# A change to a kernel

A Trainium2 kernel in raw Bass for eight cores. Each change is traced through the code before it is run; then its result is given, and at the end why.

## The inputs

From the reference program:

~~~python
D_MODEL = 1024
BATCH = 8
SEQ = 2048
DEPTH = 2
CHUNK = 64
Q_BLOCK = 128
N_A = DEPTH // 2
N_B = DEPTH - N_A
CONV_W = 3
N_HEADS = 8
QK_NOPE = 128
QK_ROPE = 64
V_HEAD = 128
Q_LORA = 384
KV_LORA = 256
D_FF = 2816
ROPE_THETA = 10000.0
EPS = 1e-6
NEG_INF = -1e30
MAX_POS_OFFSET = 8192
kernel_name = 'yoco_shortconv_mla_convffn'
def setup_inputs(seed: int = 0) -> dict:
    key = jax.random.key(seed)
    ks = jax.random.split(key, 32)
    f32 = jnp.float32
    resid = (2 * DEPTH) ** -0.5
    def w(k, shape, fan_in, extra=1.0):
        return jax.random.normal(k, shape, f32) * (fan_in ** -0.5) * extra
    def gain(k, shape):
        return 1.0 + 0.02 * jax.random.normal(k, shape, f32)
    x = jax.random.normal(ks[0], (BATCH, SEQ, D_MODEL), f32)
    offsets = jax.random.randint(ks[1], (BATCH, 1), 0, MAX_POS_OFFSET, dtype=jnp.int32)
    positions = offsets + jnp.arange(SEQ, dtype=jnp.int32)[None, :]
    return {
        'x': x,
        'positions': positions,
        'attn_norm': gain(ks[2], (DEPTH, D_MODEL)),
        'ffn_norm': gain(ks[3], (DEPTH, D_MODEL)),
        'final_norm': gain(ks[4], (D_MODEL,)),
        'sc_w_in': w(ks[5], (N_A, D_MODEL, 3 * D_MODEL), D_MODEL),
        'sc_conv_w': w(ks[6], (N_A, CONV_W, D_MODEL), CONV_W),
        'sc_w_out': w(ks[7], (N_A, D_MODEL, D_MODEL), D_MODEL, resid),
        'kv_in_norm': gain(ks[8], (D_MODEL,)),
        'w_dkv': w(ks[9], (D_MODEL, KV_LORA), D_MODEL),
        'kv_latent_norm': gain(ks[10], (KV_LORA,)),
        'w_kr': w(ks[11], (D_MODEL, QK_ROPE), D_MODEL),
        'w_uk': w(ks[12], (KV_LORA, N_HEADS * QK_NOPE), KV_LORA),
        'w_uv': w(ks[13], (KV_LORA, N_HEADS * V_HEAD), KV_LORA),
        'w_dq': w(ks[14], (N_B, D_MODEL, Q_LORA), D_MODEL),
        'q_latent_norm': gain(ks[15], (N_B, Q_LORA)),
        'w_uq': w(ks[16], (N_B, Q_LORA, N_HEADS * (QK_NOPE + QK_ROPE)), Q_LORA),
        'w_o': w(ks[17], (N_B, N_HEADS * V_HEAD, D_MODEL), N_HEADS * V_HEAD, resid),
        'ffn_w_up': w(ks[18], (DEPTH, D_MODEL, 2 * D_FF), D_MODEL),
        'ffn_conv_w': w(ks[19], (DEPTH, CONV_W, D_FF), CONV_W),
        'ffn_conv_b': 0.02 * jax.random.normal(ks[20], (DEPTH, D_FF), f32),
        'ffn_w_down': w(ks[21], (DEPTH, D_FF, D_MODEL), D_FF, resid),
    }
~~~

## The kernel

This version passes the check below. Parts that the changes do not touch are left out, as marked.

~~~python
import contextlib
import math
import numpy as np
import concourse.bass as bass
import concourse.mybir as mybir
from concourse.bass_utils import run_bass_kernel_spmd
F32 = mybir.dt.float32
BF16 = mybir.dt.bfloat16
I32 = mybir.dt.int32
ALU = mybir.AluOpType
AF = mybir.ActivationFunctionType
S = 2048
D = 1024
NTT = 4
TT = 512
DFF = 2816
NHC = 22
GRP = 4
NHEAD = 8
EPS = 1e-6
SCALE = 192.0 ** -0.5
TWO_PI = 2.0 * math.pi
PI_LIM = 3.1415925
K = 1024
VW = 130
HSLOT = 12 * K + 16 * VW * 2
C_ATTN = 0
C_FFN = 16
C_FINAL = 32
C_KVIN = 40
C_KVLAT = 48
C_QLAT = 50
# ... lines 33 to 35 left out
C_INVF = 256
C_SIGN = 257
C_BIAS = 258
C_NCOL = 264
GROUPS = [(g0, min(g0 + GRP, NHC)) for g0 in range(0, NHC, GRP)]
# ... lines 41 to 46 left out
        self.after = {}
    def up(self, event, by=1):
        self.value += by
        assert event not in self.after, event
        self.after[event] = self.value
        return self.sem, by
    def at(self, event):
        return self.sem, (0 if self.known is None else self.known[event])
# ... lines 55 to 58 left out
    def wait_ge(self, sem, value):
        if value > self.seen.get(sem.name, 0):
            self.q.wait_ge(sem, value)
            self.seen[sem.name] = value
class Banks:
    def __init__(self):
        self.bank = {}
        self.before = {}
# ... lines 67 to 76 left out
    def take(self, name, product):
        r = self.rings[name]
        b = r[0][r[1] % len(r[0])]
        r[1] += 1
# ... lines 81 to 94 stand in the diff
    for name, ids in (("mb", range(6)), ("nb", (6, 7)), ("s", (0, 1, 2)), ("o", (3, 4, 5)), ("m7", (6, 7))):
        bk.ring(name, ids)
    ring = {"main": "mb"}
    def put(*some):
        for st in some:
            kind = st[0]
            if kind == "sqm":
                if st[2] == 0:
                    bk.take("mb" if st[1][0] in ("lq", "lk") else "nb", ("norm", st[1]))
            elif kind in ("unit", "oc", "up", "down", "lat", "kr", "krj"):
                bk.take("mb", st)
            elif kind in ("qx", "qn", "kn", "qp", "vh"):
                bk.take(ring["main"], st)
            elif kind == "score":
                bk.take("s", st)
            elif kind == "pv" and st[3] == 0:
                bk.take("o", ("o",) + st[1:3] + (0,))
                bk.take("o", ("o",) + st[1:3] + (1,))
            steps.append(st)
    def fill(lists, i):
# ... lines 115 to 150 stand in the diff
            unit(j, tt, f[j])
    for j in range(4):
# ... lines 153 to 158 stand in the diff
            unit(j, tt)
        if j + 2 < 8:
            put(("win", j + 2))
# ... lines 162 to 168 stand in the diff
        def up(j, tt, downs=()):
            put(("up", l, j, tt, 0))
            if opening:
                put(*opening.pop(0))
            put(("up", l, j, tt, 1))
            if opening:
                put(*opening.pop(0))
            put(("taps", l, j, tt))
            while lag:
                put(lag.pop(0))
            silu, gate = ("silu", l, j, tt), ("gate", l, j, tt)
            if downs:
                put(silu, *downs)
                put(gate)
            else:
                lag.extend((silu, gate))
            for _ in range(2):
                if fillers:
                    put(fillers.pop(0))
        put(("dn", l, 0), ("dn", l, 1))
        for gi in range(LASTG + 1):
# ... lines 190 to 195 stand in the diff
            per = len(todo) // ((g1 - g0) * NTT)
            order = [(j, tt) for j in range(g0, g1) for tt in range(NTT)]
            if gi == 0:
# ... lines 199 to 208 left out
            if 0 < gi < LASTG:
                put(("dn", l, gi + 1))
        put(*fillers)
        put(*lag)
# ... lines 213 to 219 stand in the diff
            fill(beside, i)
        put(("kr", tt), ("table", tt))
        fill(beside, 5)
        q, k = ("lq", tt), ("lk", tt)
        return [[("sq", q, 0, 2)], [("sq", q, 2, 1), ("sqm", q, 0, 2), ("krj", tt)],
                [("sq", k, 0, 2), ("sqm", q, 2, 1)], [("fin", q), ("sqm", k, 0, 2)],
# ... lines 226 to 237 stand in the diff
        pair, out = (hd + 1) // 2, []
        for tt in range(NTT):
            some = [(kind, hd, tt) for kind in ("qn", "kn", "vh")]
            if pair < NHEAD // 2 and tt // 2 == (hd + 1) % 2:
                some = [("qx", pair, tt)] + some[:2] + [("qp", pair, tt)] + some[2:]
# ... lines 243 to 251 left out
        return [(kind, 0, tt) for kind in ("qx", "qn", "kn", "qp", "vh")]
    put(("blank", 0))
    for i, p in enumerate([(kind, 0, 0) for kind in ("qx", "qn", "kn", "vh")]):
# ... lines 255 to 261 stand in the diff
            first.setdefault(i, []).append(p)
    first[28] = [("wa", "uq", 2), ("wa", "qr", 2)]
    blocks = [(hd, qt, kb) for hd in range(NHEAD) for qt in range(NTT) for kb in range(4 * qt + 4)]
# ... lines 265 to 269 left out
    for i, (hd, qt, kb) in enumerate(blocks):
# ... lines 271 to 287 left out
        if kb == 4 * qt + 1:
            put(("even", hd, qt, 0))
        elif kb == 4 * qt + 3:
            put(("even", hd, qt, 1))
# ... lines 292 to 316 stand in the diff
    steps, bk = plan()
    def dram(name, shape, dt, kind="ExternalInput"):
        return nc.dram_tensor(name, shape, dt, kind=kind).ap()
    xT_d = dram("xT", [NTT, 128, 8 * TT], F32)
# ... lines 321 to 328 left out
    wkr_d = dram("w_kr", [128, 8 * 128], F32)
    wuk_d = dram("w_uk", [128, 2 * 1024], F32)
    wuv_d = dram("w_uv", [128, 2 * 1024], F32)
    wdq_d = dram("w_dq", [128, 8 * 384], F32)
# ... lines 333 to 338 stand in the diff
            def __init__(self, name, nbytes):
                h = stack.enter_context(nc.sbuf_tensor("sb_" + name, [128, nbytes // 2], BF16))
                self.view = {BF16: h[:, :], F32: h[:, :].bitcast(F32), I32: h[:, :].bitcast(I32)}
            def at(self, off, n, dt=BF16, p0=0, p1=128):
                sz = 2 if dt == BF16 else 4
                return self.view[dt][p0:p1, off // sz: off // sz + n]
        hbuf = Mem("h", 64 * K)
        A = Mem("A", 32 * K)
        B = Mem("B", 2 * HSLOT + 2 * VW)
        W1 = Mem("W1", 4 * K)
        W2 = Mem("W2", 12 * K)
        W3 = Mem("W3", 12 * K)
        W4 = Mem("W4", 16 * K)
        Dg = Mem("Dg", 512 + 8 * K)
        E = Mem("E", 18 * K)
        cst = Mem("cst", 4 * C_NCOL)
        cb = Mem("cb", 1024)
# ... lines 356 to 361 stand in the diff
            signals[name] = sig
            return sig
        signals = {}
        pe_done = signal("pe_done")
        act_done = signal("act_done")
        dve_done = signal("dve_done")
        pool_done = signal("pool_done")
        cst_in, cb_in, pos_in = signal("cst_in"), signal("cb_in"), signal("pos_in")
        x_in = [signal("x0_in_%d" % i) for i in range(4)] + [signal("x%d_in" % t) for t in range(1, NTT)]
        win_in = [signal("win_in_%d" % i) for i in range(4)]
# ... lines 372 to 377 left out
        wqr_in = [signal("wqr_in_%d" % i) for i in range(2)]
        sin_moved = [signal("sin_moved_%d" % t) for t in range(NTT)]
        cos_moved = [signal("cos_moved_%d" % t) for t in range(NTT)]
        kr_moved = signal("kr_moved")
# ... lines 382 to 387 stand in the diff
        ones = cb.at(0, 128)
        Jm = cb.at(256, 128)
        ident = cb.at(512, 128)
        swap = cb.at(768, 128)
        def bank(product, lo=0, hi=TT, p0=0, p1=128):
            return banks[bk.bank[product]][p0:p1, lo:hi]
        def H(c, tt, n=1):
            return hbuf.at((tt * 8 + c) * 2 * K, n * TT, F32)
        def As(c, tt):
            return A.at((tt * 8 + c) * K, TT)
# ... lines 398 to 402 left out
        def panel(oc):
            return W4.at(oc * 2 * K, 1024)
        def up_slot(j):
            return W3.at((j % 3) * 4 * K, 2048)
        def dn_slot(gi):
            g0, g1 = GROUPS[gi]
            return W4.at((gi % 2) * 8 * K, (g1 - g0) * 1024).rearrange("p (j n) -> p j n", j=g1 - g0)
        def ab(j, tt):
            return Bs(((j // GRP) % 2) * 4 + j % GRP, tt)
# ... lines 412 to 435 left out
        def ckv(c, tt):
            return Dg.at((c * 4 + tt) * K, TT)
        def cq(c, tt):
            return W3.at((c * 4 + tt) * K, TT)
        def kr(tt, p1=128):
            return W2.at(8 * K + tt * K, TT, BF16, 0, p1)
        def raw(tt, c, n=1):
            return (E.at(c * 2 * K, n * TT, F32), B.at(HSLOT + 2 * c * K, n * TT, F32))[tt % 2]
# ... lines 444 to 447 left out
        def values_first(hd):
            at = (hd % 2) * HSLOT // 2 + 4 * K
            v = B.view[BF16]
            return bass.AP(v.tensor, v.offset + at, [list(v.ap[0]), [HSLOT - at, 2], [1, 129]])
        def flat_out(hd, qt, qb=0, n=4):
            return E.at((8, 9, 14, 15)[qt] * K + qb * 256, n * 128)
        def pt(i):
# ... lines 455 to 469 stand in the diff
                sq_no[st] = len(sq_no)
        sq_of = {i: st for st, i in sq_no.items()}
        def sq_slot(st):
            return sq.at((sq_no[st] % 2) * 2 * K, st[3] * TT)
# ... lines 474 to 477 left out
        for st in steps:
# ... lines 479 to 481 left out
        for st in exp_no:
# ... lines 483 to 487 left out
        def tensor(q):
# ... lines 489 to 492 left out
            for st in steps:
                kind = st[0]
                if kind == "sqm":
                    _, nm, c0, n = st
# ... lines 497 to 500 left out
                    pe.wait_ge(*act_done.at(("sq",) + st[1:]))
                    for i in range(n):
                        ins = q.matmul(bank(product), ones, sq_slot(("sq",) + st[1:])[:, i * TT:(i + 1) * TT],
                                       start=(c0 + i == 0), stop=(c0 + i == N_CHUNKS.get(nm[0], 8) - 1))
                    ins.then_inc(*pe_done.up(st))
                elif kind == "unit":
                    _, j, tt, gi = st
                    slot, w = win_slot(j)
# ... lines 509 to 525 stand in the diff
                            src = Bs(k, tt)
# ... lines 527 to 534 stand in the diff
                    wv = up_slot(j).rearrange("p (k t n) -> p k t n", k=8, t=2)
# ... lines 536 to 542 stand in the diff
                    if kind == "down":
                        _, l, gi, tt, oc = st
                        gis = (gi,)
                    else:
                        _, which, oc, tt = st
                        l = int(which[-1])
                        gis = (LASTG - 1, LASTG)
                    bank_free(st)
                    todo = [(gi, j) for gi in gis for j in range(*GROUPS[gi])]
# ... lines 552 to 558 stand in the diff
                    tt = st[1]
                    bank_free(st)
                    pe.wait_ge(*pool_done.at(("fold", "kr" if kind == "kr" else "dq" if st[2] >= 2 else "dkv", 7)))
                    for k in range(8):
                        if kind == "kr":
                            w = wkr[:, k, :]
                        elif st[2] >= 2:
# ... lines 566 to 572 stand in the diff
                    bank_free(st)
                    pe.wait_ge(*dve_done.at(("read", ("kr", st[1]))))
                    q.matmul(bank(st), Jm, RTk, start=True, stop=True).then_inc(*pe_done.up(st))
                elif kind == "qp":
                    bank_free(st)
                    pe.wait_ge(*dve_done.at(("read", ("qx",) + st[1:])))
                    q.matmul(bank(st), swap, qsin(st[2]), start=True, stop=True).then_inc(*pe_done.up(st))
                elif kind in ("qx", "qn"):
                    _, which, tt = st
                    if kind == "qn":
                        wq = wuq_slot(which)
                        pe.wait_ge(*wuq_in[which % 2].at(which))
                    else:
                        wq = wqr_slot(which)
                        pe.wait_ge(*wqr_in[which % 2].at(which))
                    bank_free(st)
                    for k in range(3):
                        pe.wait_ge(*dve_done.at(("sc", ("lq", tt), k)))
                        ins = q.matmul(bank(st), wq[:, k, :], cq(k, tt), start=(k == 0), stop=(k == 2))
                    ins.then_inc(*pe_done.up(st))
                elif kind == "kn":
                    _, hd, tt = st
                    pe.wait_ge(*wuk_in.at("w_uk"))
                    bank_free(st)
                    for k in range(2):
                        pe.wait_ge(*dve_done.at(("sc", ("lk", tt), k)))
                        ins = q.matmul(bank(st), wukv[:, k, hd * 128:(hd + 1) * 128], ckv(k, tt),
# ... lines 600 to 627 left out
                elif kind == "pv":
                    _, hd, qt, kb = st
# ... lines 630 to 632 left out
                    for qb in range(c0 // 128, 4):
# ... lines 634 to 638 left out
                        if kb == 0 and qb % 2 == 0:
                            ins = q.matmul(bank(o, 0, 258), p, values_first(hd), start=True, stop=False)
                        else:
                            ins = q.matmul(bank(o, lo, lo + 129), p, values(hd)[:, kb, 0:129], start=False,
                                           stop=(qb % 2 == 1 and kb == 4 * qt + qb))
                    ins.then_inc(*pe_done.up(st))
        def scalar(q):
            act = Engine(q)
            for st in steps:
                kind = st[0]
                if kind == "sq":
                    _, nm, c0, n = st
# ... lines 651 to 665 stand in the diff
                    last = [s_ for s_ in sq_no if s_[1] == nm][-1]
                    before = fin_before.get(st)
                    act.wait_ge(*pe_done.at(("sqm",) + last[1:]))
                    act.wait_ge(*dve_done.at("eps"))
                    if before is not None:
                        act.wait_ge(*dve_done.at(("sc", before, N_CHUNKS.get(before[0], 8) - 1)))
                    q.activation(out=ninv(nm), in_=bank(("norm", nm)), func=AF.Ln, bias=ccol_eps,
# ... lines 673 to 678 stand in the diff
                    if conv_no[st] >= 2:
                        act.wait_ge(*dve_done.at(("read", ("unit",) + conv_of[conv_no[st] - 2][1:] + (1,))))
                    act.wait_ge(*pe_done.at(g))
                    q.copy(out=E.at((conv_no[st] % 2) * 2 * K, TT, F32), in_=bank(g)).then_inc(*act_done.up(("read", g)))
                elif kind == "taps":
                    _, l, j, tt = st
# ... lines 685 to 688 left out
                    q.copy(out=Dg.at(512 + tt * 2 * K, TT, F32), in_=bank(g)).then_inc(*act_done.up(("read", g)))
                elif kind == "silu":
                    _, l, j, tt = st
                    i = taps_no[("taps", l, j, tt)]
                    if i >= 2:
                        act.wait_ge(*dve_done.at(("read", ("up",) + taps_of[i - 2][1:] + (1,))))
# ... lines 695 to 697 left out
                elif kind == "sin":
                    for tt in range(NTT):
                        act.wait_ge(*dve_done.at(("rot", tt, 8)))
                        q.activation(out=T0(tt), in_=T0(tt), func=AF.Sin, bias=ccol(C_BIAS),
                                     scale=ccol(C_SIGN)).then_inc(*act_done.up(("sin", tt)))
                elif kind == "lat":
                    _, tt, c = st
# ... lines 705 to 734 left out
        for st in steps:
# ... lines 736 to 740 left out
        for st in steps:
# ... lines 742 to 748 left out
        def vector(q):
# ... lines 750 to 752 left out
            q.memset(ccol_eps, EPS).then_inc(*dve_done.up("eps"))
            def add_to_h(product, oc, tt):
                dve.wait_ge(*pe_done.at(product))
                if ("h", oc, tt) in dve_done.after:
                    dve.wait_ge(dve_done.sem, dve_done.after[("h", oc, tt)])
                q.tensor_tensor(out=H(oc, tt), in0=bank(product), in1=H(oc, tt), op=ALU.add).then_inc(
                    *dve_done.up(("read", product)))
                dve_done.after[("h", oc, tt)] = dve_done.value
            def evict(product, dst, p1=128):
                dve.wait_ge(*pe_done.at(product))
# ... lines 763 to 778 stand in the diff
                    m0 = 512 + (i % 3) * 2560
                    y = E.at((2 + i % 2) * 2 * K, TT, F32)
# ... lines 781 to 788 left out
                    dve.wait_ge(*act_done.at(("read", ("unit", j, tt, 0))))
                    q.tensor_tensor(out=Dg.at(m0, TT, F32), in0=bank(u), in1=E.at((i % 2) * 2 * K, TT, F32),
                                    op=ALU.mult).then_inc(*dve_done.up(("read", u)))
                    dve.wait_ge(*dve_done.at(("read", u)))
# ... lines 793 to 914 left out
                elif kind == "even":
                    _, hd, qt, half = st
# ... lines 917 to 919 left out
                    if hd:
                        dve.wait_ge(*turned[qt].at((hd - 1, qt)))
                    dve.wait_ge(*pe_done.at(("pv", hd, qt, 4 * qt + 2 * half + 1)))
                    q.reciprocal(out=inv, in_=bank(o, 128, 258)[:, ::129]).then_inc(*dve_done.up(("inv", hd, qt, half)))
                    dve.wait_ge(*dve_done.at(("inv", hd, qt, half)))
                    for i in range(2):
                        ins = q.tensor_scalar(out=flat_out(hd, qt, 2 * half + i, 1),
                                              in0=bank(o, i * 129, i * 129 + 128), scalar1=inv[:, i:i + 1],
                                              scalar2=None, op0=ALU.mult)
                    ins.then_inc(*dve_done.up(("read", o)))
        def gpsimd(q):
            pool = Engine(q)
            def fold(name, dst, off, ncol, gcol):
                for k in range(8):
                    q.tensor_scalar(out=dst[:, k, :], in0=W2.at(off + k * ncol * 4, ncol, F32), scalar1=ccol(gcol + k),
                                    scalar2=None, op0=ALU.mult).then_inc(*pool_done.up(("fold", name, k)))
# ... lines 936 to 950 stand in the diff
            for st in steps:
                kind = st[0]
# ... lines 953 to 956 left out
                elif kind == "wup":
                    _, l, j = st
# ... lines 959 to 962 left out
                    else:
                        pool.wait_ge(*pe_done.at(("qn", NHEAD - 1, 3)))
                    q.dma_start(out=up_slot(j), in_=wup_d[l, j], max_dma_last_dim=4096).then_inc(
                        *wup_in[j % 3].up((l, j), 16))
                elif kind == "dn":
                    _, l, gi = st
                    g0, g1 = GROUPS[gi]
                    if gi >= 2:
                        pool.wait_ge(*pe_done.at(("down", l, gi - 2, 3, 7)))
                    else:
                        pool.wait_ge(*pe_done.at(("oc", ("w_out", "w_o")[l], 7, 3)))
                    q.dma_start(out=dn_slot(gi), in_=wdn_d[l, g0:g1].rearrange("j p n -> p j n"),
                                max_dma_last_dim=4096).then_inc(*dn_in[gi % 2].up((l, gi), 16))
# ... lines 976 to 981 stand in the diff
                elif kind == "stage" and st[1] == 2:
                    pool.wait_ge(*kvst_in[2].at("w"))
                    fold("dq", wdq, 0, 384, C_ATTN + 8)
                elif kind == "wa":
                    if st[1] == "uk":
                        pool.wait_ge(*pe_done.at(("down", 0, 3, 3, 7)))
                        q.dma_start(out=wuk, in_=wuk_d[:, :], max_dma_last_dim=4096).then_inc(*wuk_in.up("w_uk", 16))
                    elif st[1] == "uv":
                        pool.wait_ge(*pe_done.at(("oc", "down0", 7, 3)))
                        q.dma_start(out=wuv, in_=wuv_d[:, :], max_dma_last_dim=4096).then_inc(*wuv_in.up("w_uv", 16))
                    else:
                        n = st[2]
                        if n < 2:
                            pool.wait_ge(*pe_done.at(("oc", "down0", 7, 3)))
                        else:
                            pool.wait_ge(*pe_done.at(("qn" if st[1] == "uq" else "qx", n - 2, 3)))
                        if st[1] == "uq":
                            q.dma_start(out=wuq_slot(n), in_=wuq_d[n].rearrange("p (k n) -> p k n", k=3),
                                        max_dma_last_dim=4096).then_inc(*wuq_in[n % 2].up(n, 16))
                        else:
                            q.dma_start(out=wqr_slot(n), in_=wqr_d[n].rearrange("p (k n) -> p k n", k=3),
                                        max_dma_last_dim=4096).then_inc(*wqr_in[n % 2].up(n, 16))
                elif kind == "krj" and st[1] == 3:
                    pool.wait_ge(*pe_done.at(("lat", 3, 1)))
                    q.memset(W1.at(0, S, BF16, 0, 64), 0.0).then_inc(*pool_done.up("zero odd kr"))
                elif kind == "wo":
                    oc = st[1]
                    pool.wait_ge(*pe_done.at(("vh", NHEAD - 1, 3)))
                    q.dma_start(out=panel(oc), in_=wo_d[oc], max_dma_last_dim=4096).then_inc(*wo_in[oc].up("w_o", 16))
        def sync(q):
            sp = Engine(q)
# ... lines 1013 to 1024 stand in the diff
                elif kind == "stage" and st[1] == 1:
                    sp.wait_ge(*pool_done.at(("fold", "kr", 7)))
                    q.dma_start(out=W2.at(0, 3072, F32), in_=wdq_d[:, :]).then_inc(*kvst_in[2].up("w", 16))
                elif kind == "rot" and st[2] == 0:
                    tt = st[1]
                    if tt:
                        sp.wait_ge(*dve_done.at(("rot", tt - 1, 6)))
                    q.dma_start(out=E.at(8 * K, TT, I32), in_=pos_d[:, tt * TT:(tt + 1) * TT]).then_inc(
                        *pos_in.up(tt, 16))
                elif kind == "table":
                    tt = st[1]
                    sp.wait_ge(*dve_done.at(("read", ("kr", tt))))
# ... lines 1037 to 1039 left out
                    sp.wait_ge(*sin_moved[tt].at(96))
                    q.dma_start(out=T0(tt)[64:128, :], in_=T0(tt)[0:64, :]).then_inc(*cos_moved[tt].up("cos", 16))
                elif kind == "krj" and st[1] == 3:
                    sp.wait_ge(*pe_done.at(("lat", 3, 1)))
                    sp.wait_ge(*dve_done.at(("read", st)))
                    q.dma_start(out=W1.at(0, S, BF16, 64, 128), in_=W2.at(8 * K, S, BF16, 0, 64)).then_inc(
                        *kr_moved.up("kr", 16))
                elif kind == "turn":
                    _, hd, qt = st
                    for half in range(2):
                        sp.wait_ge(*dve_done.at(("read", ("o", hd, qt, half))))
                    if hd >= 6:
                        sp.wait_ge(*dve_done.at(("read", ("qx", 3, 3))))
                    q.dma_start_transpose(out=As(hd, qt).rearrange("p (b n) -> p b n", b=4),
# ... lines 1054 to 1067 stand in the diff
            block.vector(vector)
            block.gpsimd(gpsimd)
            block.sync(sync)
    return nc, {name: sig.after for name, sig in signals.items()}
def build():
    _, known = build_once(None)
# ... lines 1074 to 1076 left out
def _kchunk(w):
    K, N = w.shape
    return np.ascontiguousarray(w.reshape(K // 128, 128, N).transpose(1, 0, 2))
def _prep_shared(inp):
    f = np.float32
    sh = {}
    cst = np.zeros((128, C_NCOL), f)
    def put(col, vec):
        n = vec.shape[0] // 128
        cst[:, col:col + n] = vec.reshape(n, 128).T
# ... lines 1087 to 1099 left out
    half = 32
# ... lines 1101 to 1111 left out
    cb[:, 384:512] = (pp[:, None] == (pp[None, :] ^ 32)).astype(f)
    cb[:, 128:256] = (pp[:, None] % 64 == pp[None, :] % 64).astype(f)
    sh["cb"] = cb
# ... lines 1115 to 1125 stand in the diff
    sh["w_down"] = np.ascontiguousarray(inp["ffn_w_down"].reshape(2, NHC, 128, 1024))
    sh["w_dkv"] = _kchunk(inp["w_dkv"]).reshape(128, 8 * 256)
    wkr = inp["w_kr"]
# ... lines 1129 to 1134 left out
    sh["w_uq"] = np.ascontiguousarray(wuq[..., 0:128].transpose(2, 0, 1, 3)).reshape(8, 128, 3 * 128)
    wqr = wuq[..., 128:192].reshape(128, 3, 4, 128)
    sh["w_qr"] = np.ascontiguousarray(wqr.transpose(2, 0, 1, 3)).reshape(4, 128, 3 * 128)
# ... lines 1138 to 1144 stand in the diff
def run(inputs, trace=False):
    inp = {k: np.asarray(v) for k, v in inputs.items()}
# ... lines 1147 to 1149 left out
    sh = _prep_shared(inp)
    in_maps = []
    for b in range(8):
        m = dict(sh)
        m.update(_prep_core(inp, b))
        in_maps.append(m)
# ... lines 1156 to 1163 stand in the diff
    return out
~~~

## The check

Each version is built for the chip and then run in the instruction-level simulator with its race detector on. The run must end, and the outputs must be finite and agree with the reference within bounds. A version can fail by a data race, a semaphore race, a deadlock, NaN or inf, wrong values, a read of memory that it has not written, or a refusal by the build. The simulator fills memory that was never written with NaN and refuses most reads of bytes that still belong to an earlier tile. The race detector takes semaphore waits and drains, with what follows from them, as order. Queue order serves between TensorE's matmuls and transposes, except in the row-tile case below; on another engine it does not order a compute instruction's write after an earlier compute instruction's read, whatever the distance. It also counts as data races, when nothing orders them, two engines on one PSUM bank and 32-partition quadrant, reads included; two matmuls from different row tiles of one tiling mode into one bank and quadrant; and two Pool instructions in which different Q7 cores both read or both write the same 16 partitions, the cores being counted from each operand's start partition. A wait on an engine's compute instruction covers its earlier compute instructions. Most reads of SBUF or PSUM bytes last written under another tensor's name are refused, padding included.

## Change 1, to the kernel above

~~~diff
--- before.py
+++ after.py
@@ -81,14 +81,8 @@
         self.bank[product] = b
         self.before[product] = self.holder.get(b)
         self.holder[b] = product
-def closing(nm, n):
-    out = [[] for _ in range(n)]
-    out[0] = [("sq", nm, 6, 2), ("sqm", nm, 4, 2)]
-    out[1] = [("sqm", nm, 6, 2)]
-    out[2] = [("fin", nm)]
-    for c in range(8):
-        out[3 + c * (n - 3) // 8].append(("sc", nm, c))
-    return out
+def closing(nm):
+    return [[("bfin", nm, 3)], [("bsc", nm, 3)]]
 def plan():
     steps = []
     bk = Banks()
@@ -115,36 +109,35 @@
         if i < len(lists):
             put(*lists[i])
     def squares(nm):
-        return [("sq", nm, c, 2) for c in (0, 2, 4, 6)]
-    def sums(nm):
-        return [("sqm", nm, c, 2) for c in (0, 2, 4, 6)]
+        return [("bsq", nm, b) for b in range(4)]
+    def inverses(nm):
+        return [("bfin", nm, b) for b in range(4)]
     def scales(nm):
-        return [("sc", nm, c) for c in range(8)]
-    def opened(nm):
-        return [[("sq", nm, 6, 2), ("sqm", nm, 4, 2)], [("sqm", nm, 6, 2)], [("fin", nm)] + scales(nm)[0:2]] + [
-            scales(nm)[i:i + 2] for i in (2, 4, 6)]
+        return [("bsc", nm, b) for b in range(4)]
     def out_tiles(which, tt, nm, beside=()):
         for oc in range(8):
             put(("oc", which, oc, tt))
             fill(beside, oc)
+            if oc % 2:
+                put(("bsq", nm, oc // 2))
+            elif oc:
+                put(("bfin", nm, oc // 2 - 1))
             if oc in (3, 5, 7):
-                put(("sq", nm, oc - 3, 2))
-            if oc in (5, 7):
-                put(("sqm", nm, oc - 5, 2))
+                put(("bsc", nm, oc // 2 - 1))
     def unit(j, tt, beside=()):
         for gi in range(3):
             put(("unit", j, tt, gi))
             fill(beside, gi)
         put(("conv", j, tt))
     def beside_units(nm):
-        q, m, sc = squares(nm), sums(nm), scales(nm)
+        q, f, sc = squares(nm), inverses(nm), scales(nm)
         if nm == ("n0", 1):
-            return [[], [[], q[0:2], q[2:4] + m[0:2]], [m[2:4], [("fin", nm)], sc[0:3]], [sc[3:6], sc[6:8]]]
-        return [[q[0:1], q[1:2] + m[0:1], q[2:3] + m[1:2]], [q[3:4] + m[2:3], m[3:4], [("fin", nm)]],
-                [sc[0:3], sc[3:6], sc[6:8]], []]
-    for a, b in zip(squares(("n0", 0)), sums(("n0", 0))):
-        put(a, b)
-    put(("fin", ("n0", 0)), *scales(("n0", 0)))
+            return [[], [[], q[0:1], f[0:1] + q[1:2]], [sc[0:1] + f[1:2] + q[2:3], sc[1:2] + f[2:3] + q[3:4],
+                                                        sc[2:3] + f[3:4]], [sc[3:4]]]
+        return [[q[0:1], f[0:1] + q[1:2], sc[0:1] + f[1:2]], [q[2:3], sc[1:2] + f[2:3] + q[3:4], f[3:4]],
+                [sc[2:3], sc[3:4]], []]
+    for some in zip(squares(("n0", 0)), inverses(("n0", 0)), scales(("n0", 0))):
+        put(*some)
     for tt in range(3):
         f = beside_units(("n0", tt + 1))
         for j in range(4):
@@ -153,6 +146,7 @@
         unit(j, 3)
         if j < 2:
             put(("win", j + 4))
+    put(("gain", "n1"))
     bk.resize("mb", 8)
     for j in range(4, 8):
         for tt in range(NTT):
@@ -162,7 +156,7 @@
     bk.resize("mb", 6)
     def proj_stage(which, n):
         for tt in range(NTT):
-            out_tiles(which, tt, (n, tt), closing((n, tt - 1), 8) if tt else ())
+            out_tiles(which, tt, (n, tt), closing((n, tt - 1)) if tt else ())
     def ffn(l, first, opening):
         fillers = []
         lag = []
@@ -190,6 +184,8 @@
             g0, g1 = GROUPS[gi]
             if l == 0 and gi in (0, 1, 2):
                 put(("stage", gi))
+            if l == 1 and gi == 1:
+                put(("gain", "n4"))
             if l == 0 and gi == 3:
                 fillers.extend(("rot", tt, i) for tt in range(NTT) for i in range(9))
             todo = [("down", l, gi - 1, tt, oc) for tt in range(NTT) for oc in range(8)] if 0 < gi < LASTG else []
@@ -213,7 +209,7 @@
         bk.resize("mb", 6)
     put(*[("wup", 0, j) for j in range(3)])
     proj_stage("w_out", "n1")
-    ffn(0, True, opened(("n1", 3)))
+    ffn(0, True, closing(("n1", 3)))
     def kvq(tt, beside):
         for i, c in enumerate((2, 3, 4, 0, 1)):
             put(("lat", tt, c))
@@ -226,12 +222,12 @@
                 [("fin", k), ("sc", q, 0), ("sc", q, 1)], [("sc", q, 2), ("sc", k, 0), ("sc", k, 1)]]
     put(("sin",), ("wa", "uk"))
     out_tiles("down0", 0, ("n2", 0))
-    out_tiles("down0", 1, ("n2", 1), closing(("n2", 0), 8))
-    out_tiles("down0", 2, ("n2", 2), closing(("n2", 1), 8))
-    lat = kvq(0, closing(("n2", 2), 6))
+    out_tiles("down0", 1, ("n2", 1), closing(("n2", 0)))
+    out_tiles("down0", 2, ("n2", 2), closing(("n2", 1)))
+    lat = kvq(0, closing(("n2", 2)))
     out_tiles("down0", 3, ("n2", 3), lat)
     put(("wa", "uq", 0), ("wa", "qr", 0), ("wa", "uv"), ("wa", "uq", 1), ("wa", "qr", 1))
-    lat = kvq(1, closing(("n2", 3), 6))
+    lat = kvq(1, closing(("n2", 3)))
     lat = kvq(2, lat)
     lat = kvq(3, lat)
     def head_pieces(hd):
@@ -255,7 +251,7 @@
         put(p)
         fill(lat, i)
     put(("qp", 0, 0), *lat[4] + lat[5])
-    put(("blank", 1))
+    put(("blank", 1), ("gain", "n3"))
     first = {}
     for tt, slots in ((1, (0, 0, 2, 1, 4)), (2, (6, 7, 13, 8, 15)), (3, (17, 18, 25, 20, 27))):
         for i, p in zip(slots, first_pieces(tt)):
@@ -292,25 +288,12 @@
             put(("turn", hd, qt))
     bk.restart("mb")
     proj_stage("w_o", "n3")
-    ffn(1, False, opened(("n3", 3)))
-    for tt in range(3):
-        out_tiles("down1", tt, ("n4", tt), closing(("n4", tt - 1), 8) if tt else ())
+    ffn(1, False, closing(("n3", 3)))
+    for tt in range(NTT):
+        out_tiles("down1", tt, ("n4", tt), closing(("n4", tt - 1)) if tt else ())
         if tt:
             put(("store", tt - 1))
-    last, beside = ("n4", 3), closing(("n4", 2), 8)
-    for oc in range(8):
-        put(("oc", "down1", oc, 3))
-        fill(beside, oc)
-        if oc in (3, 5):
-            put(("sq", last, oc - 3, 2))
-        if oc == 5:
-            put(("sqm", last, 0, 2))
-        if oc == 6:
-            put(("sq", last, 4, 1), ("sq", last, 5, 1), ("sqm", last, 2, 2))
-    put(("sq", last, 6, 1), ("sqm", last, 4, 1), ("sqm", last, 5, 1))
-    put(("store", 2))
-    put(("sq", last, 7, 1), ("sqm", last, 6, 1), ("sqm", last, 7, 1), ("fin", last), *scales(last))
-    put(("last store",))
+    put(("bfin", ("n4", 3), 3), ("bsc", ("n4", 3), 3), ("last store",))
     return steps, bk
 def build_once(known):
     nc = bass.Bass("TRN2", target_bir_lowering=False)
@@ -333,6 +316,7 @@
     wuq_d = dram("w_uq", [8, 128, 3 * 128], F32)
     wqr_d = dram("w_qr", [4, 128, 3 * 128], F32)
     wo_d = dram("w_o", [8, 128, 8 * 128], F32)
+    gain_d = dram("gains", [4, 128, D], F32)
     out_d = dram("outT", [NTT, 128, 8 * TT], F32, kind="ExternalOutput")
     with contextlib.ExitStack() as stack:
         class Mem:
@@ -356,6 +340,7 @@
         sq = Mem("sq", 4 * K)
         rsb = Mem("rs", 2 * K)
         hal = Mem("hal", 64)
+        stat = Mem("stat", 640)
         banks = [stack.enter_context(nc.psum_tensor("ps%d" % i, [128, TT], F32)) for i in range(8)]
         def signal(name):
             sig = Signal(stack.enter_context(nc.semaphore(name)), None if known is None else known[name])
@@ -382,6 +367,8 @@
         wo_in = [signal("wo_in_%d" % i) for i in range(8)]
         turned = [signal("turned_%d" % i) for i in range(NTT)]
         out_done = signal("out_done")
+        gain_in = signal("gain_in")
+        across = [signal("across_%d" % i) for i in range(4)]
         def ccol(i):
             return cst.at(4 * i, 1, F32)
         ccol_eps = ccol(C_NCOL - 1)
@@ -455,15 +442,29 @@
             return E.at(i * K, TT)
         def nsrc(nm, c, n=1):
             st, tt = nm
-            return raw(tt, 2 + c, n) if st == "lq" else raw(tt, c, n) if st == "lk" else H(c, tt, n)
+            return raw(tt, 2 + c, n) if st == "lq" else raw(tt, c, n)
         def ndst(nm, c):
             st, tt = nm
-            return cq(c, tt) if st == "lq" else ckv(c, tt) if st == "lk" else H(c, tt) if st == "n4" else As(c, tt)
+            return cq(c, tt) if st == "lq" else ckv(c, tt)
         def ninv(nm):
-            return {"lq": B.at(HSLOT + 11 * K, TT, F32), "lk": B.at(HSLOT + 13 * K, TT, F32)}.get(nm[0], rsb.at(0, TT, F32))
+            return {"lq": B.at(HSLOT + 11 * K, TT, F32), "lk": B.at(HSLOT + 13 * K, TT, F32)}[nm[0]]
+        gain = sq.at(0, D, F32)
+        def ssum(nm, b):
+            return stat.at(16 * (4 * int(nm[0][1]) + nm[1]) + 4 * b, 1, F32)
+        def sinv(nm, b):
+            return stat.at(320 + 16 * (4 * int(nm[0][1]) + nm[1]) + 4 * b, 1, F32)
+        def rows(nm, b):
+            if nm[0] != "n2":
+                return E.at((10 + 2 * b) * K, D)
+            return W3.at((2 + 4 * b) * K, D) if b < 3 else rsb.at(0, D)
+        def norm_before(nm):
+            return (nm[0], nm[1] - 1) if nm[1] else ("n%d" % (int(nm[0][1]) - 1), 3)
+        def normed(eng, nm):
+            for b in range(4):
+                eng.wait_ge(*across[b].at((nm, b)))
         N_CHUNKS = {"lq": 3, "lk": 2}
         N_FEAT = {"lq": 384.0, "lk": 256.0}
-        N_GAIN = {"n0": C_ATTN, "n1": C_FFN, "n2": None, "n3": C_FFN + 8, "n4": C_FINAL, "lq": C_QLAT, "lk": C_KVLAT}
+        N_GAIN = {"lq": C_QLAT, "lk": C_KVLAT}
         sq_no = {}
         for st in steps:
             if st[0] == "sq":
@@ -509,17 +510,15 @@
                     wv = w.rearrange("p (k t n) -> p k t n", k=8, t=3)
                     pe.wait_ge(*win_in[slot].at(j))
                     bank_free(st)
+                    normed(pe, ("n0", tt))
                     for k in range(8):
-                        pe.wait_ge(*dve_done.at(("sc", ("n0", tt), k)))
                         ins = q.matmul(bank(st), wv[:, k, (1, 2, 0)[gi], :], As(k, tt), start=(k == 0), stop=(k == 7))
                     ins.then_inc(*pe_done.up(st))
                 elif kind == "oc" and st[1] in ("w_out", "w_o"):
                     _, which, oc, tt = st
-                    wv = panel(oc).rearrange("p (k n) -> p k n", k=8)
+                    b, half = oc // 2, oc % 2
                     if which == "w_out":
                         pe.wait_ge(*wout_in.at("w_out"))
-                    else:
-                        pe.wait_ge(*wo_in[oc].at("w_o"))
                     bank_free(st)
                     for k in range(8):
                         if which == "w_out":
@@ -527,8 +526,10 @@
                             pe.wait_ge(*dve_done.at(("z", k, tt)))
                         else:
                             src = As(k, tt)
+                            pe.wait_ge(*wo_in[k].at("w_o"))
                             pe.wait_ge(*turned[tt].at((k, tt)))
-                        ins = q.matmul(bank(st), wv[:, k, :], src, start=(k == 0), stop=(k == 7))
+                        ins = q.matmul(bank(st), src[:, b * 128:(b + 1) * 128], panel(k)[:, half * TT:(half + 1) * TT],
+                                       start=(k == 0), stop=(k == 7))
                     ins.then_inc(*pe_done.up(st))
                 elif kind == "up":
                     _, l, j, tt, half = st
@@ -536,7 +537,7 @@
                     pe.wait_ge(*wup_in[j % 3].at((l, j)))
                     bank_free(st)
                     for k in range(8):
-                        pe.wait_ge(*dve_done.at(("sc", (("n1", "n3")[l], tt), k)))
+                        normed(pe, (("n1", "n3")[l], tt))
                         ins = q.matmul(bank(st), wv[:, k, half, :], As(k, tt), start=(k == 0), stop=(k == 7))
                     ins.then_inc(*pe_done.up(st))
                 elif kind == "down" or kind == "oc":
@@ -552,7 +553,8 @@
                     for gi, j in todo:
                         pe.wait_ge(*dn_in[gi % 2].at((l, gi)))
                         pe.wait_ge(*dve_done.at(("read", ("up", l, j, tt, 1))))
-                        ins = q.matmul(bank(st), dn_slot(gi)[:, j - GROUPS[gi][0], oc * 128:(oc + 1) * 128], ab(j, tt),
+                        ins = q.matmul(bank(st), ab(j, tt)[:, oc // 2 * 128:(oc // 2 + 1) * 128],
+                                       dn_slot(gi)[:, j - GROUPS[gi][0], oc % 2 * TT:(oc % 2 + 1) * TT],
                                        start=((gi, j) == todo[0]), stop=((gi, j) == todo[-1]))
                     ins.then_inc(*pe_done.up(st))
                 elif kind in ("lat", "kr"):
@@ -566,7 +568,7 @@
                             w = wdq[:, k, (st[2] - 2) * 128:(st[2] - 1) * 128]
                         else:
                             w = wdkv[:, k, st[2] * 128:(st[2] + 1) * 128]
-                        pe.wait_ge(*dve_done.at(("sc", ("n2", tt), k)))
+                        normed(pe, ("n2", tt))
                         ins = q.matmul(bank(st), w, As(k, tt), start=(k == 0), stop=(k == 7))
                     ins.then_inc(*pe_done.up(st))
                 elif kind == "krj":
@@ -651,15 +653,10 @@
                     if sq_no[st] >= 2:
                         act.wait_ge(*pe_done.at(("sqm",) + sq_of[sq_no[st] - 2][1:]))
                     for c in range(c0, c0 + n):
-                        if nm[0] == "n0":
-                            act.wait_ge(*(x_in[c // 2].at("x") if nm[1] == 0 else x_in[3 + nm[1]].at("x")))
-                        elif nm[0] == "lq":
+                        if nm[0] == "lq":
                             act.wait_ge(*act_done.at(("read", ("lat", nm[1], 2 + c))))
-                        elif nm[0] == "lk":
+                        else:
                             act.wait_ge(*act_done.at(("read", ("lat", nm[1], c))))
-                        else:
-                            which = {"n1": "w_out", "n2": "down0", "n3": "w_o", "n4": "down1"}[nm[0]]
-                            act.wait_ge(*dve_done.at(("read", ("oc", which, c, nm[1]))))
                     q.activation(out=sq_slot(st), in_=nsrc(nm, c0, n), func=AF.Square).then_inc(*act_done.up(st))
                 elif kind == "fin":
                     nm = st[1]
@@ -673,6 +670,30 @@
                                  scale=1.0 / N_FEAT.get(nm[0], float(D))).then_inc(*act_done.up(("read", ("norm", nm))))
                     act.wait_ge(*act_done.at(("read", ("norm", nm))))
                     q.activation(out=ninv(nm), in_=ninv(nm), func=AF.Exp, scale=-0.5).then_inc(*act_done.up(st))
+                elif kind == "bsq":
+                    _, nm, b = st
+                    if nm[0] == "n0":
+                        act.wait_ge(*(x_in[b].at("x") if nm[1] == 0 else x_in[3 + nm[1]].at("x")))
+                    else:
+                        which = {"n1": "w_out", "n2": "down0", "n3": "w_o", "n4": "down1"}[nm[0]]
+                        act.wait_ge(*dve_done.at(("read", ("oc", which, 2 * b, nm[1]))))
+                        act.wait_ge(*dve_done.at(("read", ("oc", which, 2 * b + 1, nm[1]))))
+                    if nm != ("n0", 0):
+                        before = norm_before(nm)
+                        if before[0] == "n4":
+                            act.wait_ge(*act_done.at(("bsq", before, b)))
+                        else:
+                            act.wait_ge(*across[b].at((before, b)))
+                    q.activation(out=rows(nm, b), in_=H(2 * b, nm[1], 2), func=AF.Square,
+                                 accum_out=ssum(nm, b)).then_inc(*act_done.up(st))
+                elif kind == "bfin":
+                    _, nm, b = st
+                    act.wait_ge(*dve_done.at("eps"))
+                    act.wait_ge(*act_done.at(("bsq", nm, b)))
+                    q.activation(out=sinv(nm, b), in_=ssum(nm, b), func=AF.Ln, bias=ccol_eps,
+                                 scale=1.0 / D).then_inc(*act_done.up(("ln", nm, b)))
+                    act.wait_ge(*act_done.at(("ln", nm, b)))
+                    q.activation(out=sinv(nm, b), in_=sinv(nm, b), func=AF.Exp, scale=-0.5).then_inc(*act_done.up(st))
                 elif kind == "conv":
                     _, j, tt = st
                     g = ("unit", j, tt, 0)
@@ -763,16 +784,24 @@
                 q.tensor_copy(out=dst, in_=bank(product, 0, TT, 0, p1)).then_inc(*dve_done.up(("read", product)))
             for st in steps:
                 kind = st[0]
-                if kind == "sc":
+                if kind == "bsc":
+                    _, nm, b = st
+                    dst = H(2 * b, nm[1], 2) if nm[0] == "n4" else rows(nm, b)
+                    dve.wait_ge(*act_done.at(("bfin", nm, b)))
+                    if nm[0] == "n2":
+                        q.tensor_scalar(out=dst, in0=H(2 * b, nm[1], 2), scalar1=sinv(nm, b), scalar2=None,
+                                        op0=ALU.mult).then_inc(*dve_done.up(st))
+                    else:
+                        dve.wait_ge(*gain_in.at(nm[0]))
+                        q.scalar_tensor_tensor(out=dst, in0=H(2 * b, nm[1], 2), scalar=sinv(nm, b), in1=gain,
+                                               op0=ALU.mult, op1=ALU.mult).then_inc(*dve_done.up(st))
+                elif kind == "sc":
                     _, nm, c = st
+                    if nm == ("lq", 2):
+                        normed(dve, ("n2", 3))
                     dve.wait_ge(*act_done.at(("fin", nm)))
-                    col = N_GAIN[nm[0]]
-                    if col is None:
-                        q.tensor_tensor(out=ndst(nm, c), in0=nsrc(nm, c), in1=ninv(nm), op=ALU.mult).then_inc(
-                            *dve_done.up(st))
-                    else:
-                        q.scalar_tensor_tensor(out=ndst(nm, c), in0=nsrc(nm, c), scalar=ccol(col + c), in1=ninv(nm),
-                                               op0=ALU.mult, op1=ALU.mult).then_inc(*dve_done.up(st))
+                    q.scalar_tensor_tensor(out=ndst(nm, c), in0=nsrc(nm, c), scalar=ccol(N_GAIN[nm[0]] + c),
+                                           in1=ninv(nm), op0=ALU.mult, op1=ALU.mult).then_inc(*dve_done.up(st))
                 elif kind == "conv":
                     _, j, tt = st
                     i = conv_no[st]
@@ -936,15 +965,23 @@
             def load_win(j):
                 slot, w = win_slot(j)
                 q.dma_start(out=w, in_=win_d[j], max_dma_last_dim=4096).then_inc(*win_in[slot].up(j, 16))
+            def load_x(tt):
+                q.dma_start(out=H(0, tt, 8), in_=xT_d[tt], max_dma_last_dim=4096).then_inc(*x_in[3 + tt].up("x", 16))
             q.dma_start(out=cb.at(0, 512), in_=cb_d[:, :], max_dma_last_dim=4096).then_inc(*cb_in.up("cb", 16))
             pool.wait_ge(*x_in[1].at("x"))
             load_win(0)
             pool.wait_ge(*x_in[3].at("x"))
             load_win(1)
+            pool.wait_ge(*win_in[0].at(0))
+            load_x(1)
             pool.wait_ge(*win_in[1].at(1))
             load_win(2)
             pool.wait_ge(*x_in[4].at("x"))
             load_win(3)
+            pool.wait_ge(*win_in[2].at(2))
+            load_x(2)
+            pool.wait_ge(*win_in[3].at(3))
+            load_x(3)
             pool.wait_ge(*x_in[6].at("x"))
             q.dma_start(out=W4.at(0, 8 * K).rearrange("p (o n) -> p o n", o=8), in_=wout_d.rearrange("o p n -> p o n"),
                         max_dma_last_dim=4096).then_inc(*wout_in.up("w_out", 16))
@@ -976,6 +1013,7 @@
                 elif kind == "stage" and st[1] == 1:
                     pool.wait_ge(*cst_in.at("cst"))
                     pool.wait_ge(*kvst_in[0].at("w"))
+                    normed(pool, ("n1", 3))
                     fold("dkv", wdkv, 0, 256, C_KVIN)
                     pool.wait_ge(*kvst_in[1].at("w"))
                     fold("kr", wkr, 8 * K, 128, C_KVIN)
@@ -1013,12 +1051,25 @@
             q.dma_start(out=cst.at(0, C_NCOL, F32), in_=cst_d[:, :]).then_inc(*cst_in.up("cst", 16))
             for i in range(4):
                 q.dma_start(out=H(2 * i, 0, 2), in_=xT_d[0, :, i * 1024:(i + 1) * 1024]).then_inc(*x_in[i].up("x", 16))
-            for tt, slot in ((1, 0), (2, 2), (3, 3)):
-                sp.wait_ge(*win_in[slot].at(slot))
-                q.dma_start(out=H(0, tt, 8), in_=xT_d[tt]).then_inc(*x_in[3 + tt].up("x", 16))
+                if i == 0:
+                    q.dma_start(out=gain, in_=gain_d[0]).then_inc(*gain_in.up("n0", 16))
             for st in steps:
                 kind = st[0]
-                if kind == "stage" and st[1] == 0:
+                if kind == "bsc" and st[1][0] != "n4":
+                    _, nm, b = st
+                    sp.wait_ge(*dve_done.at(st))
+                    q.dma_start_transpose(
+                        out=A.at(nm[1] * 8 * K, 8 * TT).rearrange("p (k n) -> p k n", k=8)[:, :, b * 128:(b + 1) * 128],
+                        in_=rows(nm, b)).then_inc(*across[b].up((nm, b), 16))
+                elif kind == "gain":
+                    if st[1] == "n3":
+                        for nm, last in ((("lq", 3), 2), (("lk", 3), 0)):
+                            sp.wait_ge(*pe_done.at(("sqm", nm, last, 1 if last else 2)))
+                    else:
+                        sp.wait_ge(*dve_done.at(("bsc", ({"n1": "n0", "n4": "n3"}[st[1]], 3), 3)))
+                    q.dma_start(out=gain, in_=gain_d[{"n1": 1, "n3": 2, "n4": 3}[st[1]]]).then_inc(
+                        *gain_in.up(st[1], 16))
+                elif kind == "stage" and st[1] == 0:
                     sp.wait_ge(*pe_done.at(("unit", 7, 3, 2)))
                     q.dma_start(out=W2.at(0, 2048, F32), in_=wdkv_d[:, :]).then_inc(*kvst_in[0].up("w", 16))
                     q.dma_start(out=W2.at(8 * K, 1024, F32), in_=wkr_d[:, :]).then_inc(*kvst_in[1].up("w", 16))
@@ -1054,14 +1105,14 @@
                                           in_=flat_out(hd, qt)).then_inc(*turned[qt].up((hd, qt), 16))
                 elif kind == "store":
                     tt = st[1]
-                    sp.wait_ge(*dve_done.at(("sc", ("n4", tt), 7)))
+                    sp.wait_ge(*dve_done.at(("bsc", ("n4", tt), 3)))
                     q.dma_start(out=out_d[tt], in_=H(0, tt, 8)).then_inc(*out_done.up(tt, 16))
                 elif kind == "last store":
-                    for c, n in ((0, 2), (2, 2), (4, 2), (6, 1), (7, 1)):
-                        sp.wait_ge(*dve_done.at(("sc", ("n4", 3), c + n - 1)))
-                        q.dma_start(out=out_d[3, :, c * TT:(c + n) * TT], in_=H(c, 3, n)).then_inc(
-                            *out_done.up((3, c + n - 1), 16))
-                    sp.wait_ge(*out_done.at((3, 7)))
+                    for b in range(4):
+                        sp.wait_ge(*dve_done.at(("bsc", ("n4", 3), b)))
+                        q.dma_start(out=out_d[3, :, 2 * b * TT:2 * (b + 1) * TT], in_=H(2 * b, 3, 2)).then_inc(
+                            *out_done.up((3, b), 16))
+                    sp.wait_ge(*out_done.at((3, 3)))
         with nc.Block() as block:
             block.tensor(tensor)
             block.scalar(scalar)
@@ -1115,11 +1166,10 @@
     w_in = _kchunk(inp["sc_w_in"][0])
     w_in = w_in.reshape(128, 8, 3, 8, 128).transpose(3, 0, 1, 2, 4)
     sh["w_in"] = np.ascontiguousarray(w_in).reshape(8, 128, 8 * 3 * 128)
-    def panels(w):
-        t = _kchunk(w).reshape(128, 8, 8, 128).transpose(2, 0, 1, 3)
-        return np.ascontiguousarray(t).reshape(8, 128, 8 * 128)
-    sh["w_out"] = panels(inp["sc_w_out"][0])
-    sh["w_o"] = panels(inp["w_o"][0])
+    gains = np.stack([inp["attn_norm"][0], inp["ffn_norm"][0], inp["ffn_norm"][1], inp["final_norm"]]).astype(f)
+    sh["gains"] = np.ascontiguousarray(np.broadcast_to(gains[:, None, :], (4, 128, D)))
+    sh["w_out"] = np.ascontiguousarray(inp["sc_w_out"][0].reshape(8, 128, D))
+    sh["w_o"] = np.ascontiguousarray(inp["w_o"][0].reshape(8, 128, D))
     wup = np.stack([_kchunk(inp["ffn_w_up"][l]) for l in range(2)])
     wup = wup.reshape(2, 128, 8, 2, NHC, 128).transpose(0, 4, 1, 2, 3, 5)
     sh["w_up"] = np.ascontiguousarray(wup).reshape(2, NHC, 128, 8 * 2 * 128)
@@ -1138,7 +1188,7 @@
     return sh
 def _prep_core(inp, b):
     x = inp["x"][b]
-    xT = np.ascontiguousarray(x.T.reshape(8, 128, NTT, TT).transpose(2, 1, 0, 3)).reshape(NTT, 128, 8 * TT)
+    xT = np.ascontiguousarray(x.reshape(NTT, 4, 128, D).transpose(0, 2, 1, 3)).reshape(NTT, 128, 8 * TT)
     pos = np.ascontiguousarray(np.broadcast_to(inp["positions"][b].astype(np.int32)[None, :], (128, S)))
     return {"xT": xT, "pos": pos}
 _NC_CACHE = []
@@ -1156,8 +1206,8 @@
     res = run_bass_kernel_spmd(nc, in_maps, core_ids=list(range(8)), trace=trace)
     outs = []
     for b in range(8):
-        oT = np.asarray(res.results[b]["outT"]).reshape(NTT, 128, 8, TT)
-        outs.append(oT.transpose(0, 3, 2, 1).reshape(S, D))
+        oT = np.asarray(res.results[b]["outT"]).reshape(NTT, 128, 4, D)
+        outs.append(oT.transpose(0, 2, 1, 3).reshape(S, D))
     return np.stack(outs).astype(np.float32), res
 def kernel(**inputs):
     out, _ = run(inputs)
~~~

### Trace

1. Hunks in order.
   - `closing`, `squares`, `inverses`, `scales`, `out_tiles`, `beside_units`: norms n0 to n4 become `bsq`/`bfin`/`bsc` per 128-token block b; `opened` goes.
   - `proj_stage`, `ffn`, `kvq`, tail: new fill lists and `gain` steps.
   - `gain_d`, `stat` (640 B), `gain_in`, `across[0..3]`: new tensors and semaphores.
   - `gain` on `sq`; `rows` on E 10K to 18K, or W3/rsb for n2; `ssum`/`sinv` on `stat`.
   - PE: `unit`, `up` and `lat` wait `normed`; `oc` and `down` swap operands, so tokens sit on PSUM partitions.
   - ACT: `bsq` and `bfin` added. DVE: `bsc` added, `sc` narrowed to lq/lk.
   - Pool: x loads moved here, one `normed` before the folds. SP: transposes from `rows` into A, gain loads, stores by block.
   - Host: x and output in token-major form, `w_out` and `w_o` as row panels, gains broadcast over the partitions.

2. Schedule of one tile in `out_tiles`. oc=1 gives `bsq` 0, oc=2 `bfin` 0, oc=3 `bsq` 1 and `bsc` 0, oc=4 `bfin` 1, oc=5 `bsq` 2 and `bsc` 1, oc=6 `bfin` 2, oc=7 `bsq` 3 and `bsc` 2. `closing` supplies `bfin` 3 and `bsc` 3 in the next tile; n4 tile 3 gets them in the last `put`. Every block occurs once, in order. Closed.

3. Layout. `oc` uses `src[:, b*128:(b+1)*128]` as stationary and `panel(k)[:, half*TT:(half+1)*TT]` as moving: K=128, M=128, N=512 fp32, one bank. The output goes to `H(oc, tt)` with oc = 2b + half, so `H(2*b, tt, 2)` is 1024 features of block b. `_prep_core` produces the same order, and the output is undone by `transpose(0, 2, 1, 3)`. `w_o` panel k is rows k*128 on, head k, and each k waits `wo_in[k]`. `down` slices `dn_slot` the same way. Closed.

4. Sizes and first writes. `sinv` of n4, tile 3, b=3 ends at 320+16*19+12+4 = 640, the size of `stat`. `gain` is 4 KiB, all of `sq`. `rows` ends at 16K+2K = 18K, the end of E. `ssum` is written by `accum_out` before `bfin` reads it, which waits `bsq`; the second activation waits `ln`. `scalar_tensor_tensor` has a [128,1] scalar and two SBUF inputs starting at partition 0. `rsb` holds 1024 bf16. Closed.

5. Semaphore `across[b]`: can two DMAs be in flight on it? `bsq` for the next tile waits `across[b].at((before, b))`, and its DMA follows its `bsc`, so the previous count of 16 is complete before the next increment. The Trainium skill's DMA page warns that two in-flight DMAs sharing a semaphore can satisfy a wait early; this wait prevents that. `gain_in` is also spaced: the n1 load waits `("bsc", ("n0", 3), 3)`, which itself waited the n0 load. Closed.

6. Overwriting of `gain`. The lq/lk squares write `sq` after `lat`, which waits `across` of n2; that transpose waits an n2 `bsc`, later on DVE than the n1 ones, and a wait covers earlier instructions. The n3 load waits the last `sqm` of both lq and lk at tile 3. The n4 load waits the last n3 `bsc`, and its step at gi == 1 comes after the opening has been placed. Closed.

7. A as transpose destination. For n3, tile tt, b=0 the DMA writes columns 0:128 of every k slice, while later `oc` still read `As(k, tt)`. They read block oc//2 columns only, and `bsc` b waits through `bfin` and `bsq` on both oc 2b and 2b+1. Disjoint or ordered. For n1 and n2 the projections read B, and earlier readers of A precede them on PE. Closed.

8. n2 rows in W3: 2K, 6K and 10K, two KiB each. `cq(c, tt)` at (4c+tt)K for tt 0 and 1 uses 0, 1, 4, 5, 8, 9K, apart from rows. For tt 2 and 3 it overlaps, and `normed(dve, ("n2", 3))` precedes `("lq", 2)`. The first n2 write comes after the first layer's up matmuls through `down0`. Closed.

9. E rows for n0 and n1. Conv copies use 0 to 4K and `y` 4K to 8K, below 10K. Some E users are in lines left out; the Pool folds after the n1 rows have `normed(pool, ("n1", 3))`. Nothing printed conflicts.

10. E rows for n3. `rows(nm, 2)` is `E.at(14 * K, D)`, bytes 14K to 16K. `flat_out` places qt=2 at 14K and qt=3 at 15K, 1 KiB each. Those are exactly the sources of turns (7,2) and (7,3): `in_=flat_out(hd, qt)` with increments on `turned[2]` and `turned[3]`. Is `bsq ("n3", 0), 2` ordered after those DMA reads?

11. Its waits: `dve_done` for `("read", ("oc", "w_o", 4, 0))` and 5, and `across[2].at((("n2", 3), 2))`, long past. Going backward, DVE waits PE `oc` 4 and 5 at tile 0. PE there waits `turned[tt].at((k, tt))` with tt=0 only, all eight k, so `turned[0]`. `turned[2]` is first waited for (7,2) at oc of tile 2, `turned[3]` at tile 3. `wo_in` comes from Pool after `("vh", 7, 3)`, which precedes the turns.

12. Could another edge close it? `even` waits `turned[qt].at((hd - 1, qt))`, so head 7 waits only head 6. DVE having written `flat_out` orders the write before ACT, not the DMA's read. SP issues the turns before the n3 transposes, but issue order is not completion; the DMA page says completion is not FIFO per issuing engine, and SP prints no wait on `turned`. `bank_free` is in left-out lines, but the bank dependencies concern PSUM holders, which no DMA reads. Nothing printed connects `turned[2]` or `turned[3]` to ACT before this write.

13. The old norm wrote its squares into `sq`, never into these E bytes, so this write is new. In time, six projections of eight matmuls lie between the last `even` and the `bsq`, so the DMA may well have finished; values could come out right. The detector takes waits and drains, with what follows from them, as order between a DMA and another engine, and none printed orders this pair, so an ACT write against a DMA read of E 14K to 16K is a data race on every schedule.

14. Remaining places. n4: `bsq` waits the prior `bsq` and, at tile 0, `across` of n3; `bsc` writes H in place after `bfin`. Stores wait `bsc` 3 or each b, the last wait covering `(3, 3)`. Pool's `load_x(1)` follows `win_in[0]` and precedes the wait on `x_in[4]`, so no cycle there. All transposes are issued from SP, one stream. No fault.

15. Weighing: data movement and arithmetic close, and the only open place is `rows` of n3, tile 0, b=2 against turns (7,2) and (7,3). A data race is forecast; left-out lines could hold an extra wait, but none printed does.

Verdict before the run: it fails with a data race (chance of passing: 14 in 100).

### Result

The version failed with a data race.

~~~text
RaceCondition: Single-core race (core 0)
WRITE(sb_E) without proper synchronization with prior op READ(sb_E) that updates turned_2 to 128, but this WRITE only waited on turned_2 >= 112. The prior op is SDMA packets on HWDGE queue of SP (qSPDynamicHW) engines 0,1,2,3,4,5,6,7,8,9,10,11,12,13,14,15 (#114 on engine 0).
Prior Instruction I-15668 :  SP DmaTransposeAnt out=[dt.bfloat16@sb_A_set+11776:[[16384, 128], [128, 4], [1, 128]]] in=[dt.bfloat16@sb_E_set+7168:[[9216, 128], [1, 512]]] tile_src_rows=16 tile_src_cols=128  update:S[turned_2]+=16
Current Instruction I-11058 : ACT Activation out=[dt.bfloat16@sb_E_set+7168:[[9216, 128], [1, 1024]], dt.float32@sb_stat_set+50:[[160, 128], [1, 1]]] in=[dt.float32@sb_h_set+2048:[[16384, 128], [1, 1024]], 0, 1, 0] func=ActivationFunctionType.Square  update:S[act_done]++1
~~~

## Trying a fix

Step 10 found it: I-11058 is `bsq` of ("n3", 0), b=2, writing sb_E+7168 (bf16), byte 14K; I-15668 is turn (7, 2), raising turned_2 to 128 against the ACT write's 112. Its 2 KiB also cover turn (7, 3). ACT must await both.

~~~diff
--- before.py
+++ after.py
@@ -679,4 +679,7 @@
                         act.wait_ge(*dve_done.at(("read", ("oc", which, 2 * b, nm[1]))))
                         act.wait_ge(*dve_done.at(("read", ("oc", which, 2 * b + 1, nm[1]))))
+                    if (nm, b) == (("n3", 0), 2):
+                        for qt in (2, 3):
+                            act.wait_ge(*turned[qt].at((NHEAD - 1, qt)))
                     if nm != ("n0", 0):
                         before = norm_before(nm)
~~~

ACT now waits for 128 on `turned[2]` and `turned[3]` before writing 14K to 16K. Later squares and the `bsc` writes follow that wait. Blocks 0, 1 and 3 miss the `flat_out` bytes. No cycle appears: both turns precede the n3 transposes on SP and need only finished attention outputs. No space or semaphore is added. The remaining risk is a second fault hidden by the first, in n4, the layer 1 schedule or left-out lines. Chance of passing: 80 in 100.

The patched version passed the check.

The passing run confirms that the two waits are enough for the check; the patched version was not run on a chip. The patch cures the fault and keeps the whole change; ACT's `bsq` and the work behind it give up overlap with turns (7, 2) and (7, 3). The forecast's "need only finished attention outputs" is false: these turns also have `sp.wait_ge(*dve_done.at(("read", ("qx", 3, 3))))`. No other printed place needs mending.

## Why change 1 failed

The deciding rule is the check's: only waits and drains, with what follows from them, order a DMA's read before another engine's later write. The Trainium skill's DMA page agrees that only the full completion count shows a DMA is done. Before the change these E bytes were safe from the norms, whose squares went to `sq`.

On a chip nothing holds the write back until the DMA has read, so a late transpose would send squares into A; the distance makes that unlikely, not impossible (not run).

The trace in hindsight. Steps 10 to 13 decided it and hold. The message names turn (7, 2) alone; the overlap with turn (7, 3) rests on the arithmetic of step 10, and the patched version waits for both, so no run tested either wait by itself.

Step 9 rested on left-out E users, and step 12 on left-out `bank_free`. The failing run settles step 12's doubt, and the passing run of the patched version settles step 9's for the check.

To carry over. When a new scratch buffer reuses bytes that a DMA reads, find, for every slot it covers, a wait or drain from which that DMA's completion follows, made by the writing engine or by an engine whose later work the writer waits for. A wait for an earlier tile's transposes, as here on `turned[0]`, does not cover those of later tiles.
